# A change to a kernel

A Trainium2 kernel in Tile. Each change is traced through the code before it is run; then its result is given, and at the end why.

## The inputs

From the reference program:

~~~python
D_MODEL = 1024
BATCH = 1
SEQ = 512
DEPTH = 1
DEC_BATCH = 8
DEC_SEQ = 4
PAST_LEN = 4096
PAGE_SIZE = 128
N_META = 16
D_MIX = D_MODEL
D_MLSTM = D_MIX // 2
D_LRU = D_MIX - D_MLSTM
MLSTM_HEADS = 4
MLSTM_HEAD_DIM = D_MLSTM // MLSTM_HEADS
LRU_BLOCKS = 8
LRU_BLOCK_DIM = D_LRU // LRU_BLOCKS
CONV_WIDTH = 4
LRU_C = 8.0
CHUNK = 64
D_FF = ((8 * D_MODEL // 3 + 127) // 128) * 128
EPS = 1e-6
SPLITS = [D_MLSTM, 2 * D_MLSTM, 3 * D_MLSTM, 4 * D_MLSTM, 4 * D_MLSTM + MLSTM_HEADS,
          4 * D_MLSTM + 2 * MLSTM_HEADS, 4 * D_MLSTM + 2 * MLSTM_HEADS + D_LRU]
D_IN = 4 * D_MLSTM + 2 * MLSTM_HEADS + 2 * D_LRU
kernel_name = "hymba_mlstm_rglru_macaron_step"
~~~

## The kernel

This version passes the check below. Parts that the changes do not touch are left out, as marked.

~~~python
from contextlib import ExitStack
import concourse.bass as bass
import concourse.tile as tile
from concourse import mybir
from concourse._compat import with_exitstack
F32 = mybir.dt.float32
F32R = mybir.dt.float32r
AF = mybir.ActivationFunctionType
ALU = mybir.AluOpType
PSUM = bass.MemoryType.PSUM
P = 128
KD = 8
KF = 22
T = 560
C16 = 16
TQ = T - C16
NP = 528
NB = 8
H = 4
EPS = 1e-6
NEG = -1e30
G1, GM, G2, GF = 0, 8, 16, 24
# ... lines 23 to 28 left out
GL = 68
CS = 72
# ... lines 31 to 33 left out
WO = (0, 512, 912, 1184, 1328, 1344)
WTOT = 1376
T0 = (16, 128, 256, 384, 512)
KROWS = (128, 128, 128, 128, 16, 32)
# ... lines 38 to 40 left out
def hymba_step(ctx, tc, xT, wgu1, wdn1, win, wout, wgu2, wdn2, consts, small, c0t, wrg,
# ... lines 42 to 44 left out
    cst = ctx.enter_context(tc.tile_pool(name="cst", bufs=1))
    xsp = ctx.enter_context(tc.tile_pool(name="xsp", bufs=1))
    wp = ctx.enter_context(tc.tile_pool(name="wp", bufs=3))
    tp = ctx.enter_context(tc.tile_pool(name="tp", bufs=5))
    psm = ctx.enter_context(tc.tile_pool(name="psm", bufs=3, space=PSUM))
    psa = ctx.enter_context(tc.tile_pool(name="psa", bufs=2, space=PSUM))
    chunks = []
    def ff_chunks(wgu, wdn):
        for f in range(KF):
            chunks.append((wgu[f, 0], 1024))
            chunks.append((wgu[f, 1], 1024))
        for d in range(KD):
            for c, n in ((0, 1024), (1024, 1024), (2048, 768)):
                chunks.append((wdn[d, :, c:c + n], n))
    ff_chunks(wgu1, wdn1)
    for i in range(25):
        chunks.append((win[i], 1024))
    for d in range(KD):
        chunks.append((wout[d], 1024))
    ff_chunks(wgu2, wdn2)
# ... lines 65 to 93 stand in the diff
    def mm_tile(name="ps"):
        return psm.tile([P, 2, 512], F32, tag="mm", name=name)
    def aux_tile(name="aux"):
        return psa.tile([P, 512], F32, tag="aux", name=name)
    def halves(ap, n):
# ... lines 99 to 110 stand in the diff
    for n in (1024, 512, 128, 1):
        one_m[n] = cst.tile([P, P], F32, name=f"ones{n}")
# ... lines 113 to 134 stand in the diff
        def __init__(self, gcol, c0):
# ... lines 136 to 209 stand in the diff
    act, dve, pool, pe = nc.scalar, nc.vector, nc.gpsimd, nc.tensor
    C, X, sm, om, osm, one_m = e["C"], e["X"], e["sm"], e["om"], e["osm"], e["one_m"]
    nm, n2 = e["nm"], e["n2"]
    mm_tile, aux_tile, halves = e["mm_tile"], e["aux_tile"], e["halves"]
# ... lines 214 to 219 stand in the diff
    pool.memset(ident, 0.0)
    pool.affine_select(out=ident, in_=ident, compare_op=ALU.not_equal, fill=1.0, base=0,
                       pattern=[[-1, P]], channel_multiplier=1)
    cmask = mp.tile([P, P], F32, name="cmask")
    pool.memset(cmask, 0.0)
    pool.affine_select(out=cmask, in_=cmask, compare_op=ALU.is_ge, fill=NEG, base=0,
                       pattern=[[1, P]], channel_multiplier=-1)
    smask = mp.tile([32, NB, 4], F32, name="smask")
    pool.memset(smask, 0.0)
    pool.affine_select(out=smask, in_=smask, compare_op=ALU.is_ge, fill=NEG, base=0,
# ... lines 230 to 245 stand in the diff
    pool.memset(keep[:, NP:].rearrange("p (a b) -> p a b", b=4)[:, :, 0:1], 0.0)
    lam = C[:, LAM:LAM + 4]
    lc = mp.tile([P, 8, 4], F32, name="lc")
    ab, ex, sp, nsp4, sp2, hba, hbx, lt = (lc[:, i, :] for i in range(8))
    act.activation(ab, lam, AF.Abs)
    act.activation(ex, ab, AF.Exp, scale=-1.0)
    log1p_series(dve, mp, ex, lt)
# ... lines 253 to 263 left out
        for hf in range(2):
            nc.scalar.dma_start(wrg[64 * hf:64 * hf + 64, g, :, 64 * hf:64 * hf + 64], e["wrg"][g, hf])
    ps = mm_tile("pgate")
# ... lines 267 to 275 left out
    dve.tensor_scalar(ig, ig, sm[:, 0:1], None, op0=ALU.add)
    act.activation(t2, gf, AF.Identity)
    dve.tensor_scalar(t2, t2, sm[:, 1:2], None, op0=ALU.add)
    act.activation(t1, t2, AF.Abs)
    act.activation(t1, t1, AF.Exp, scale=-1.0)
    act.activation(t1, t1, AF.Ln, bias=1.0)
    dve.scalar_tensor_tensor(lf, t2, 0.0, t1, op0=ALU.min, op1=ALU.subtract)
    def seq(ap, j):
        return ap[:, NP:T].rearrange("p (b j) -> p b j", j=4)[:, :, j]
# ... lines 285 to 291 stand in the diff
    dve.tensor_tensor_scan(mrow, d0, d1, 0.0, op0=ALU.add, op1=ALU.max)
    dve.tensor_tensor_scan(beta, keep, lf, 0.0, op0=ALU.mult, op1=ALU.add)
    A, Bc, E, WS = row("A"), row("Bc"), row("E"), row("WS")
    dve.tensor_tensor(A, beta, mrow, op=ALU.subtract)
    dve.tensor_tensor(Bc, ig, beta, op=ALU.subtract)
    act.activation(E, mrow, AF.Exp, scale=-1.0)
    dve.tensor_scalar(E, E, 1e17, None, op0=ALU.min)
    act.activation(E, E, AF.Square, scale=EPS ** 0.5)
    Wi = mp.tile([H, NB, 4], F32, name="Wi")
# ... lines 301 to 309 stand in the diff
    tot = beta[:, 0:384].rearrange("p (a b) -> p a b", b=P)[:, :, P - 1:P]
    dve.tensor_tensor(blk3(R1[:, :384], 3), blk3(Bc[:, :384], 3), tot.to_broadcast([H, 3, P]), op=ALU.add)
    dve.tensor_tensor(blk3(R23[:, :256], 2), blk3(R1[:, :256], 2),
                      tot[:, 1:3].to_broadcast([H, 2, P]), op=ALU.add)
    dve.tensor_scalar(R23[:, 256:384], R23[:, 0:128], beta[:, 383:384], None, op0=ALU.add)
    al = A[:, NP - 1:NP]
    dve.tensor_scalar(WS[:, 0:128], R23[:, 256:384], al, None, op0=ALU.add)
# ... lines 317 to 354 stand in the diff
        return ps
    def evac(ps, c0, scale=None, name="z"):
        n = (T - c0) // 2
        o = slot(name)
        ov, rv = halves(o[:, :T - c0], n), halves(r[:, c0:], n)
        if scale is None:
            dve.tensor_tensor(ov, ps[:, :, :n], rv, op=ALU.mult)
        else:
            dve.scalar_tensor_tensor(ov, ps[:, :, :n], scale, rv, op0=ALU.mult, op1=ALU.mult)
        return o
    hlru = [None] * 4
    lacc = mp.tile([P, TQ], F32, name="lacc")
# ... lines 367 to 381 stand in the diff
        xc = slot("xc")
        w = lambda j: C[:, CW + 4 * ct + j:CW + 4 * ct + j + 1]
# ... lines 384 to 389 stand in the diff
            for hf in range(2):
                pe.matmul(pz[:, hf, :292], wrg[:, g, ct, :], xc[:, hf * 292:hf * 292 + 292], start=True, stop=True)
            t = slot("th")
            act.activation(halves(t[:, :U], 292), pz[:, :, :292], AF.Tanh, bias=hb[:, ct:ct + 1], scale=0.5)
            th.append(t[:, :U])
        tr, ti = th
        a0, tt = slot("a0")[:, :U], slot("tt")[:, :U]
        act.activation(a0, tr, AF.Exp, bias=nsp4[:, ct:ct + 1], scale=nsp4[:, ct:ct + 1])
        act.activation(tt, tr, AF.Tanh, bias=sp2[:, ct:ct + 1], scale=sp2[:, ct:ct + 1])
# ... lines 399 to 409 left out
        pool.tensor_copy(start(ti), C[:, H0 + 8 * ct:H0 + 8 * ct + 8])
        hs = slot("hs")
        dve.tensor_tensor_scan(hs[:, :U], a0, ti, 0.0, op0=ALU.mult, op1=ALU.add)
        hlru[ct] = hs
        pool.tensor_copy(osm[:, O_HP + ct:O_HP + ct + 1], hs[:, NP - 1:NP])
        pool.tensor_copy(osm[:, O_HS + 8 * ct:O_HS + 8 * ct + 8], smp(hs, 3, 4)[:, :, 0])
        sq = slot("lsq") if ct else lacc
        act.activation(sq[:, :512], hs[:, C16:NP], AF.Square)
# ... lines 418 to 454 stand in the diff
                           cmask.unsqueeze(1).to_broadcast([P, 3, P]), op=ALU.add)
        pool.tensor_copy(Am[:, 496:512], Ab[:, 496:512])
        pool.tensor_tensor(Am[:16, 512:528], Ab[:16, 496:512], cmask[:16, :16], op=ALU.add)
        pool.tensor_tensor(Am[:32, 528:560], Ab[:32, 512:544], smask.rearrange("p b j -> p (b j)"), op=ALU.add)
        W = mp.tile([P, WTOT], F32, tag="W", name="W")
        def wexp(o, n, src, c, rows=P):
# ... lines 461 to 473 stand in the diff
            pe.matmul(dst, ks, qs, start=True, stop=True)
        score(pA[:, 0, :512], 0)
# ... lines 476 to 589 stand in the diff
def log1p_series(dve, mp, x, out):
    s = mp.tile([P, 3, 4], F32, name="l1p")
    z, z2, acc = s[:, 0, :], s[:, 1, :], s[:, 2, :]
    dve.tensor_scalar(z, x, 2.0, None, op0=ALU.add)
# ... lines 594 to 597 left out
    dve.tensor_scalar(acc, z2, 0.0, 2.0 / (2 * n + 1), op0=ALU.mult, op1=ALU.add)
    for k in range(n - 1, -1, -1):
        dve.tensor_tensor(acc, acc, z2, op=ALU.mult)
        dve.tensor_scalar(acc, acc, 2.0 / (2 * k + 1), None, op0=ALU.add)
    dve.tensor_tensor(out, acc, z, op=ALU.mult)
def kernel(**inputs):
# ... lines 604 to 608 left out
    def ff(gate, up, down):
        g, u = (w[0].reshape(KD, P, KF, P).transpose(2, 1, 0, 3).reshape(KF, 1, P, 1024) for w in (gate, up))
        dn = down[0].reshape(KF, P, KD, P).transpose(2, 1, 0, 3).reshape(KD, P, KF * P)
        return f(np.concatenate([g, u], axis=1)), f(dn)
    x = np.concatenate([a["meta_tokens"], a["x_prompt"][0], a["x_sample"].reshape(32, 1024)], axis=0)
    wi = a["w_in"][0]
# ... lines 615 to 625 stand in the diff
        return v.reshape(n, P).T
    consts = np.concatenate([
        vec(a["g_ff1"], 8), vec(a["g_mix"], 8), vec(a["g_ff2"], 8), vec(a["g_final"], 8),
        a["conv_w"][0].reshape(4, 4, P).transpose(2, 1, 0).reshape(P, 16),
        vec(a["conv_b"], 4), vec(a["b_rg_a"], 4), vec(a["b_rg_x"], 4), vec(a["lru_lambda"], 4),
        vec(a["g_mlstm_out"], 4), vec(a["g_lru_out"], 4),
        a["state_conv"][0].reshape(NB, 3, 4, P).transpose(3, 2, 0, 1).reshape(P, 96),
        a["state_lru_h"][0].reshape(NB, 4, P).transpose(2, 1, 0).reshape(P, 32),
        a["state_mlstm_n"][0].transpose(2, 1, 0).reshape(P, 32)], axis=1)
    bg = a["b_gates"][0]
    small = np.concatenate([bg[0:4, None], bg[4:8, None], a["state_mlstm_m"][0].T], axis=1)
    c0t = a["state_mlstm_C"][0].transpose(1, 3, 0, 2)
# ... lines 638 to 640 left out
    arrays = dict(xT=x.T.reshape(KD, P, T), wgu1=wgu1, wdn1=wdn1, win=win, wout=wout, wgu2=wgu2, wdn2=wdn2,
                  consts=consts, small=small, c0t=c0t, wrg=wrg)
# ... lines 643 to 651 left out
    yt = got["y"].reshape(1024, TQ).T
# ... lines 653 to 665 left out
~~~

## The check

Each version is built for the chip and then run in the instruction-level simulator with its race detector on. The run must end, and the outputs must be finite and agree with the reference within bounds. A version can fail by a data race, a semaphore race, a deadlock, NaN or inf, wrong values, a read of memory that it has not written, or a refusal by the build. The simulator fills memory that was never written with NaN and refuses most reads of bytes that still belong to an earlier tile. Tile gives a tile its slot at its first write; tiles of one tag take their slots in the order in which the code first writes them, while other ready work may be reordered; a deadlock over slots is found when the kernel is built. The race detector takes semaphore waits and drains, with what follows from them, as order. Queue order serves between TensorE's matmuls and transposes, except in the row-tile case below; on another engine it does not order a compute instruction's write after an earlier compute instruction's read, whatever the distance. It also counts as data races, when nothing orders them, two engines on one PSUM bank and 32-partition quadrant, reads included; two matmuls from different row tiles of one tiling mode into one bank and quadrant; and two Pool instructions in which different Q7 cores both read or both write the same 16 partitions, the cores being counted from each operand's start partition. A wait on an engine's compute instruction covers its earlier compute instructions. Most reads of SBUF or PSUM bytes last written under another tensor's name are refused, padding included.

## Change 1, to the kernel above

~~~diff
--- before.py
+++ after.py
@@ -65,29 +65,35 @@
     ready = {}
     state = {"emit": 0, "use": 0}
     AHEAD = 2
-    def prep(i):
-        src, n = chunks[i]
+    def w_tiles(i):
         raw = wp.tile([P, 1024], F32, tag="raw", name="raw")
-        nc.sync.dma_start(raw[:, :n], src)
         hi = wp.tile([P, 1024], F32R, tag="hi", name="whi")
         lo = wp.tile([P, 1024], F32R, tag="lo", name="wlo")
-        act.copy(hi[:, :n], raw[:, :n])
-        dve.tensor_tensor(lo[:, :n], raw[:, :n], hi[:, :n], op=ALU.subtract)
         ready[i] = (hi, lo)
+        return raw, hi, lo
+    def w_part(i, t, c, n):
+        raw, hi, lo = t
+        nc.sync.dma_start(raw[:, c:c + n], chunks[i][0][:, c:c + n])
+        act.copy(hi[:, c:c + n], raw[:, c:c + n])
+        dve.tensor_tensor(lo[:, c:c + n], raw[:, c:c + n], hi[:, c:c + n], op=ALU.subtract)
+    def prep_to(i):
+        while state["emit"] <= min(i, len(chunks) - 1):
+            j = state["emit"]
+            w_part(j, w_tiles(j), 0, chunks[j][1])
+            state["emit"] += 1
     def next_w():
         i = state["use"]
         state["use"] += 1
-        while state["emit"] <= min(i + AHEAD, len(chunks) - 1):
-            prep(state["emit"])
-            state["emit"] += 1
+        prep_to(i + AHEAD)
         return ready.pop(i)
-    def split_mm(ps, w, ks, xh, xl, c0, first, last, k0=0):
+    def split_mm(ps, w, ks, xh, xl, c0, first, last, hfs=(0, 1), wk=None):
         wh, wl = w
         n = (T - c0) // 2
         for j, k in enumerate(ks):
-            ws = slice((j + k0) * P, (j + k0 + 1) * P)
+            kk = k if wk is None else wk[j]
+            ws = slice(kk * P, (kk + 1) * P)
             for i, (a, b) in enumerate(((wh, xh), (wh, xl), (wl, xh))):
-                for hf in range(2):
+                for hf in hfs:
                     pe.matmul(ps[:, hf, :n], a[:, ws], b[k][:, c0 + hf * n:c0 + hf * n + n],
                               start=first and j == 0 and i == 0,
                               stop=last and j == len(ks) - 1 and i == 2)
@@ -99,12 +105,7 @@
         return ap.rearrange("p (a b) -> p a b", a=2, b=n)
     X = cst.tile([P, KD, T], F32, name="X")
     C = cst.tile([P, NCONST], F32, name="C")
-    nc.sync.dma_start(X[:, 0, :], xT[0])
-    nc.scalar.dma_start(C, consts)
-    for d in range(1, KD):
-        nc.sync.dma_start(X[:, d, :], xT[d])
     sm = cst.tile([H, 10], F32, name="sm")
-    nc.scalar.dma_start(sm, small)
     eps_c = cst.tile([P, 1], F32, name="eps_c")
     pool.memset(eps_c, EPS)
     one_m = {}
@@ -113,22 +114,18 @@
         pool.memset(one_m[n], 1.0 / n)
     osm = cst.tile([P, NOUT], F32, name="osm")
     om = cst.tile([H, 9], F32, name="om")
+    dum = cst.tile([P, 1], F32, name="dum")
     def new_xs():
         hi = [xsp.tile([P, T], F32R, tag=f"xh{k}", name=f"xh{k}") for k in range(KD)]
         lo = [xsp.tile([P, T], F32R, tag=f"xl{k}", name=f"xl{k}") for k in range(KD)]
         return hi, lo
-    def rsqrt_into(r, ps, n, pool_):
-        w = r.shape[-1]
-        v = pool_(name="rv")[:, :w]
-        act.activation(halves(v, n), ps[:, :, :n], AF.Identity, bias=eps_c)
-        act.activation(r, v, AF.Abs_reciprocal_sqrt)
-        newton(r, v, pool_)
-    def newton(r, v, pool_):
-        w = r.shape[-1]
-        t = pool_(name="rn")[:, :w]
-        dve.scalar_tensor_tensor(t, r, -0.5, v, op0=ALU.mult, op1=ALU.mult)
-        dve.tensor_tensor(t, t, r, op=ALU.mult)
+    def newton(r, v, t, c=0.0):
+        dve.scalar_tensor_tensor(t, v, c, r, op0=ALU.add, op1=ALU.mult)
+        dve.scalar_tensor_tensor(t, t, -0.5, r, op0=ALU.mult, op1=ALU.mult)
         dve.scalar_tensor_tensor(r, t, 1.5, r, op0=ALU.add, op1=ALU.mult)
+    def rsqrt(r, v, t):
+        act.activation(r, v, AF.Abs_reciprocal_sqrt, bias=eps_c)
+        newton(r, v, t, EPS)
     def tmp(name="tmp"):
         return tp.tile([P, T], F32, tag="t", name=name)
     class Norm:
@@ -136,74 +133,171 @@
             self.g, self.c0 = gcol, c0
             self.acc = cst.tile([P, T], F32, tag="acc", name="acc")
             self.r = cst.tile([P, T], F32, tag="r", name="r")
-            if gcol != GF:
-                self.hi, self.lo = new_xs()
-        def add(self, d):
+            self.hi, self.lo = new_xs()
+        def split(self, d):
             c0 = self.c0
             x = X[:, d, c0:]
-            if self.g != GF:
-                g = C[:, self.g + d:self.g + d + 1]
-                act.activation(self.hi[d][:, c0:], x, AF.Identity, scale=g)
-                dve.scalar_tensor_tensor(self.lo[d][:, c0:], x, g, self.hi[d][:, c0:].bitcast(F32),
-                                         op0=ALU.mult, op1=ALU.subtract)
+            g = C[:, self.g + d:self.g + d + 1]
+            act.activation(self.hi[d][:, c0:], x, AF.Identity, scale=g)
+            dve.scalar_tensor_tensor(self.lo[d][:, c0:], x, g, self.hi[d][:, c0:].bitcast(F32),
+                                     op0=ALU.mult, op1=ALU.subtract)
+        def square(self, d):
+            c0 = self.c0
+            x = X[:, d, c0:]
             if d == 0:
                 act.activation(self.acc[:, c0:], x, AF.Square)
             else:
                 s = tmp("sq")
                 act.activation(s[:, c0:], x, AF.Square)
                 pool.tensor_tensor(self.acc[:, c0:], self.acc[:, c0:], s[:, c0:], op=ALU.add)
+        def add(self, d):
+            self.split(d)
+            self.square(d)
         def finish(self):
             c0 = self.c0
             n = (T - c0) // 2
-            ps = mm_tile("psn")
+            t = tmp("rn")
             for hf in range(2):
-                pe.matmul(ps[:, hf, :n], one_m[1024], self.acc[:, c0 + hf * n:c0 + hf * n + n],
-                          start=True, stop=True)
-            rsqrt_into(self.r[:, c0:], ps, n, tmp)
+                o = slice(c0 + hf * n, c0 + hf * n + n)
+                ps = aux_tile("psn")
+                pe.matmul(ps[:, :n], one_m[1024], self.acc[:, o], start=True, stop=True)
+                rsqrt(self.r[:, o], ps[:, :n], t[:, o])
             return self.r
-    def ffn(nrm, c0, after):
+    def ffn_up(nrm, c0, hh, hl, f, pg, pu, r):
         n = (T - c0) // 2
-        with tc.tile_pool(name="hp", bufs=1) as hp:
-            hh = [hp.tile([P, T], F32R, name=f"hh{f}") for f in range(KF)]
-            hl = [hp.tile([P, T], F32R, name=f"hl{f}") for f in range(KF)]
-            r = None
-            for f in range(KF):
-                pg, pu = mm_tile("pg"), mm_tile("pu")
-                split_mm(pg, next_w(), range(KD), nrm.hi, nrm.lo, c0, True, True)
-                if r is None:
-                    r = nrm.finish()
-                split_mm(pu, next_w(), range(KD), nrm.hi, nrm.lo, c0, True, True)
-                t, u = tmp("t"), tmp("u")
-                tv, uv, rv = t[:, c0:], u[:, c0:], r[:, c0:]
-                dve.tensor_tensor(halves(tv, n), pg[:, :, :n], halves(rv, n), op=ALU.mult)
-                act.activation(tv, tv, AF.Silu)
-                dve.tensor_tensor(halves(uv, n), pu[:, :, :n], halves(rv, n), op=ALU.mult)
-                dve.tensor_tensor(uv, uv, tv, op=ALU.mult)
-                act.copy(hh[f][:, c0:], uv)
-                dve.tensor_tensor(hl[f][:, c0:], uv, hh[f][:, c0:], op=ALU.subtract)
-            for d in range(KD):
-                ps = mm_tile("pd")
-                for c in range(3):
-                    ks = range(8 * c, min(8 * c + 8, KF))
-                    split_mm(ps, next_w(), ks, hh, hl, c0, c == 0, c == 2)
-                xv = halves(X[:, d, c0:], n)
-                dve.scalar_tensor_tensor(xv, ps[:, :, :n], 0.5, xv, op0=ALU.mult, op1=ALU.add)
-                after.add(d)
+        t, u = tmp("t"), tmp("u")
+        tv, uv, rv = t[:, c0:], u[:, c0:], r[:, c0:]
+        dve.tensor_tensor(halves(tv, n), pg[:, :, :n], halves(rv, n), op=ALU.mult)
+        act.activation(tv, tv, AF.Silu)
+        dve.tensor_tensor(halves(uv, n), pu[:, :, :n], halves(rv, n), op=ALU.mult)
+        dve.tensor_tensor(uv, uv, tv, op=ALU.mult)
+        act.copy(hh[f][:, c0:], uv)
+        dve.tensor_tensor(hl[f][:, c0:], uv, hh[f][:, c0:], op=ALU.subtract)
+    CK = [(0, 8), (8, 16), (16, 22)]
+    def down_mm(ps, w3, hh, hl, c0, hfs=(0, 1), ck=CK):
+        for c, (a, b) in enumerate(ck):
+            w = next_w() if w3 is None else w3[c]
+            split_mm(ps, w, range(a, b), hh, hl, c0, a == 0, b == KF, hfs, range(b - a))
+    def h_tiles(hp):
+        return ([hp.tile([P, T], F32R, name=f"hh{f}") for f in range(KF)],
+                [hp.tile([P, T], F32R, name=f"hl{f}") for f in range(KF)])
+    def resid(ps, d, c0, hfs=(0, 1)):
+        n = (T - c0) // 2
+        xv = halves(X[:, d, c0:], n)[:, hfs[0]:hfs[-1] + 1]
+        dve.scalar_tensor_tensor(xv, ps[:, hfs[0]:hfs[-1] + 1, :n], 0.5, xv, op0=ALU.mult, op1=ALU.add)
     n1 = Norm(G1, 0)
-    for d in range(KD):
-        n1.add(d)
-    nm = Norm(GM, 0)
-    ffn(n1, 0, nm)
+    nc.sync.dma_start(X[:, 0, :], xT[0])
+    nc.scalar.dma_start(C, consts)
+    wt = [w_tiles(i) for i in range(3)]
+    state["emit"] = 3
+    with tc.tile_pool(name="hp1", bufs=1) as hp:
+        hh, hl = h_tiles(hp)
+        p3 = [mm_tile("pg"), mm_tile("pu"), mm_tile("pg")]
+        have_x, have_w, done = -1, [0, 0, 0], [0, 0, 0]
+        for kind, j in (("w", 0), ("x", 0), ("x", 1), ("w", 1), ("x", 2), ("w", 2), ("x", 3), ("w", 0), ("x", 4),
+                        ("w", 1), ("x", 5), ("w", 2), ("x", 6), ("x", 7)):
+            if kind == "w":
+                w_part(j, wt[j], have_w[j] * P, 512)
+                have_w[j] += 4
+            else:
+                if j:
+                    nc.sync.dma_start(X[:, j, :], xT[j])
+                n1.split(j)
+                have_x = j
+            for i in range(3):
+                ks = range(done[i], min(have_x + 1, have_w[i]))
+                if ks:
+                    split_mm(p3[i], ready[i], ks, n1.hi, n1.lo, 0, ks[0] == 0, ks[-1] == KD - 1)
+                    done[i] = ks[-1] + 1
+        nc.scalar.dma_start(sm, small)
+        for i in range(3):
+            next_w()
+        for d in range(KD):
+            n1.square(d)
+        r = None
+        for f in range(KF):
+            pg, pu = (p3[0], p3[1]) if f == 0 else (p3[2] if f == 1 else mm_tile("pg"), mm_tile("pu"))
+            if f > 1:
+                split_mm(pg, next_w(), range(KD), n1.hi, n1.lo, 0, True, True)
+            if f > 0:
+                split_mm(pu, next_w(), range(KD), n1.hi, n1.lo, 0, True, True)
+            else:
+                r = n1.finish()
+            ffn_up(n1, 0, hh, hl, f, pg, pu, r)
+        nm = Norm(GM, 0)
+        for d in range(KD):
+            ps = mm_tile("pd")
+            down_mm(ps, None, hh, hl, 0)
+            resid(ps, d, 0)
+            nm.add(d)
     n2 = Norm(G2, C16)
     mixer(tc, dict(locals()))
-    ffn_after = Norm(GF, C16)
-    ffn(n2, C16, ffn_after)
-    r = ffn_after.finish()
-    for d in range(KD):
-        yt = tmp("yt")
-        dve.scalar_tensor_tensor(yt[:, :TQ], X[:, d, C16:], C[:, GF + d:GF + d + 1], r[:, C16:],
-                                 op0=ALU.mult, op1=ALU.mult)
-        nc.sync.dma_start(y[d], yt[:, :TQ])
+    with tc.tile_pool(name="hp2", bufs=1) as hp:
+        hh, hl = h_tiles(hp)
+        r = None
+        for f in range(KF):
+            pg, pu = mm_tile("pg"), mm_tile("pu")
+            split_mm(pg, next_w(), range(KD), n2.hi, n2.lo, C16, True, True)
+            if r is None:
+                r = n2.finish()
+            split_mm(pu, next_w(), range(KD), n2.hi, n2.lo, C16, True, True)
+            ffn_up(n2, C16, hh, hl, f, pg, pu, r)
+        act.activation(dum, eps_c, AF.Abs_reciprocal_sqrt)
+        acc = cst.tile([P, T], F32, tag="acc", name="acc")
+        rf = cst.tile([P, T], F32, tag="r", name="rf")
+        g = [C[:, GF + d:GF + d + 1] for d in range(KD)]
+        def out_square(d, hf):
+            x, o = X[:, d, C16 + 272 * hf:C16 + 272 * hf + 272], slice(272 * hf, 272 * hf + 272)
+            if d == 0:
+                act.activation(acc[:, o], x, AF.Square)
+            else:
+                s = tmp("sq")
+                act.activation(s[:, :272], x, AF.Square)
+                if d == KD - 1:
+                    act.activation(x, x, AF.Identity, scale=g[d])
+                    return s
+                pool.tensor_tensor(acc[:, o], acc[:, o], s[:, :272], op=ALU.add)
+            act.activation(x, x, AF.Identity, scale=g[d])
+        for d in range(KD - 2):
+            ps = mm_tile("pd")
+            down_mm(ps, None, hh, hl, C16)
+            resid(ps, d, C16)
+            for hf in range(2):
+                out_square(d, hf)
+        nx = len(chunks) - 3
+        prep_to(nx - 1)
+        wh, wl = new_xs()
+        w7, ck7 = [], []
+        for c, (a, b) in enumerate(CK):
+            raw = wp.tile([P, 1024], F32, tag="raw", name="raw")
+            nc.sync.dma_start(raw[:, :(b - a) * P], chunks[nx + c][0])
+            for k in range(a, b, 4):
+                n = min(4, b - k)
+                src = raw[:, (k - a) * P:(k - a + n) * P]
+                hi, lo = wh[len(w7)], wl[len(w7)]
+                act.copy(hi[:, :n * P], src)
+                dve.tensor_tensor(lo[:, :n * P], src, hi[:, :n * P], op=ALU.subtract)
+                w7.append((hi, lo))
+                ck7.append((k, k + n))
+        w67 = ([ready.pop(nx - 3 + i) for i in range(3)], w7)
+        pd = [mm_tile("pd6"), mm_tile("pd7")]
+        for hf in range(2):
+            for j in range(2):
+                down_mm(pd[j], w67[j], hh, hl, C16, (hf,), (CK, ck7)[j])
+                resid(pd[j], KD - 2 + j, C16, (hf,))
+                last = out_square(KD - 2 + j, hf)
+            ps = aux_tile("psf")
+            o = slice(272 * hf, 272 * hf + 272)
+            pe.matmul(ps[:, :272], one_m[1024], acc[:, o], start=True, stop=False)
+            pe.matmul(ps[:, :272], one_m[1024], last[:, :272], start=False, stop=True)
+            rsqrt(rf[:, o], ps[:, :272], tmp("rn")[:, :272])
+            for d in range(KD):
+                x = X[:, d, C16 + 272 * hf:C16 + 272 * hf + 272]
+                eng = pool if d in (2, 5) else dve
+                eng.tensor_tensor(x, x, rf[:, o], op=ALU.mult)
+            for a, b in ((0, 4), (4, 8)):
+                nc.sync.dma_start(y[a:b, :, o].rearrange("d p t -> p d t"),
+                                  X[:, a:b, C16 + 272 * hf:C16 + 272 * hf + 272])
 @with_exitstack
 def mixer(ctx, tc, e):
     nc = tc.nc
@@ -214,6 +308,7 @@
     next_w, split_mm, newton = e["next_w"], e["split_mm"], e["newton"]
     eps_c = e["eps_c"]
     mp = ctx.enter_context(tc.tile_pool(name="mix", bufs=1))
+    dp = ctx.enter_context(tc.tile_pool(name="rows", bufs=1, space=bass.MemoryType.DRAM))
     def slot(name="slot"):
         return mp.tile([P, 592], F32, tag="s", name=name, bufs=24)
     ident = mp.tile([P, P], F32, name="ident")
@@ -230,16 +325,14 @@
                        pattern=[[4, NB], [1, 4]], channel_multiplier=-1)
     pool.affine_select(out=smask, in_=smask, compare_op=ALU.is_ge, fill=NEG, base=0,
                        pattern=[[-4, NB], [0, 4]], channel_multiplier=1)
-    seqm = mp.tile([32, NB], F32, name="seqm")
+    seqm = mp.tile([96, NB], F32, name="seqm")
     pool.memset(seqm, 1.0)
-    pool.affine_select(out=seqm, in_=seqm, compare_op=ALU.is_ge, fill=0.0, base=0,
-                       pattern=[[-4, NB]], channel_multiplier=1)
-    pool.affine_select(out=seqm, in_=seqm, compare_op=ALU.is_ge, fill=0.0, base=3,
-                       pattern=[[4, NB]], channel_multiplier=-1)
-    sel = mp.tile([H, H, P], F32, name="sel")
-    pool.memset(sel, 0.0)
-    pool.affine_select(out=sel, in_=sel, compare_op=ALU.not_equal, fill=1.0, base=0,
-                       pattern=[[-1, H], [0, P]], channel_multiplier=1)
+    for i in range(3):
+        sl = seqm[32 * i:32 * i + 32]
+        pool.affine_select(out=sl, in_=sl, compare_op=ALU.is_ge, fill=0.0, base=0,
+                           pattern=[[-4, NB]], channel_multiplier=1)
+        pool.affine_select(out=sl, in_=sl, compare_op=ALU.is_ge, fill=0.0, base=3,
+                           pattern=[[4, NB]], channel_multiplier=-1)
     keep = mp.tile([H, T], F32, name="keep")
     pool.memset(keep, 1.0)
     pool.memset(keep[:, 0:512].rearrange("p (a b) -> p a b", b=128)[:, :, 0:1], 0.0)
@@ -285,7 +378,7 @@
     m0 = sm[:, 2:10]
     d0, d1, mrow, beta = row("d0"), row("d1"), row("mrow"), row("beta")
     dve.tensor_copy(d0, lf)
-    pool.memset(seq(d0, 0), NEG)
+    dve.memset(seq(d0, 0), NEG)
     dve.tensor_copy(d1, ig)
     dve.tensor_tensor(seq(d1, 0), seq(lf, 0), m0, op=ALU.add)
     dve.tensor_tensor(seq(d1, 0), seq(d1, 0), seq(ig, 0), op=ALU.max)
@@ -301,9 +394,13 @@
     dve.tensor_tensor(Wi, A[:, NP:T].rearrange("p (b j) -> p b j", j=4),
                       m0.unsqueeze(2).to_broadcast([H, NB, 4]), op=ALU.add)
     act.activation(Wi, Wi, AF.Exp)
+    rows = dp.tile([3, H, TQ], F32, name="rows")
+    nc.sync.dma_start(rows[0], A[:, C16:])
+    nc.sync.dma_start(rows[1], E[:, C16:])
+    nc.sync.dma_start(rows[2, :, :32], Wi.rearrange("p b j -> p (b j)"))
     dve.tensor_copy(om[:, 0:1], mrow[:, NP - 1:NP])
     dve.tensor_copy(om[:, 1:9], seq(mrow, 3))
-    nc.scalar.dma_start(e["o_m"], om)
+    nc.sync.dma_start(e["o_m"], om)
     def blk3(ap, n):
         return ap.rearrange("p (a b) -> p a b", a=n, b=P)
     R1, R23 = row("R1"), row("R23")
@@ -317,38 +414,44 @@
     dve.tensor_scalar(WS[:, 128:256], R23[:, 128:256], al, None, op0=ALU.add)
     dve.tensor_scalar(WS[:, 256:384], R1[:, 256:384], al, None, op0=ALU.add)
     dve.tensor_scalar(WS[:, 384:NP], Bc[:, 384:NP], al, None, op0=ALU.add)
-    dve.tensor_tensor(WS[:, NP:T].rearrange("p (b j) -> p b j", j=4),
+    ws3 = mp.tile([H, 3, 32], F32, name="ws3")
+    dve.tensor_tensor(ws3[:, 0, :].rearrange("p (b j) -> p b j", j=4),
                       Bc[:, NP:T].rearrange("p (b j) -> p b j", j=4),
                       seq(A, 3).unsqueeze(2).to_broadcast([H, NB, 4]), op=ALU.add)
+    dve.tensor_copy(ws3[:, 1:3, :], ws3[:, 0:1, :].to_broadcast([H, 2, 32]))
     PAIR = {(0, 1): 4, (0, 2): 5, (0, 3): 6, (1, 2): 7, (1, 3): 8, (2, 3): 9}
     col = mp.tile([P, 18, H], F32, name="col")
-    pc = aux_tile("pcol")
-    def to_col(i, src):
-        n = src.shape[-1]
-        pe.matmul(pc[:n, i * H:i * H + H], src, ident[:H, :H], start=True, stop=True)
-    for b in range(4):
-        to_col(b, Bc[:, b * P:b * P + P])
-        to_col(10 + b, WS[:, b * P:b * P + P])
-    to_col(4, R1[:, 0:128])
-    to_col(7, R1[:, 128:256])
-    to_col(9, R1[:, 256:384])
-    to_col(5, R23[:, 0:128])
-    to_col(8, R23[:, 128:256])
-    to_col(6, R23[:, 256:384])
-    to_col(14, Bc[:, 512:NP])
-    to_col(15, WS[:, 512:NP])
-    to_col(16, Bc[:, NP:T])
-    to_col(17, WS[:, NP:T])
-    flat = col.rearrange("p a h -> p (a h)")
-    dve.tensor_copy(flat[:, 0:14 * H], pc[:, 0:14 * H])
-    dve.tensor_copy(flat[:16, 14 * H:16 * H], pc[:16, 14 * H:16 * H])
-    dve.tensor_copy(flat[:32, 16 * H:18 * H], pc[:32, 16 * H:18 * H])
-    act.activation(flat[:, 10 * H:14 * H], flat[:, 10 * H:14 * H], AF.Exp)
-    act.activation(flat[:16, 15 * H:16 * H], flat[:16, 15 * H:16 * H], AF.Exp)
-    act.activation(flat[:32, 17 * H:18 * H], flat[:32, 17 * H:18 * H], AF.Exp)
-    wm = mp.tile([32, H, NB], F32, name="wm")
-    for h in range(H):
-        dve.tensor_scalar(wm[:, h, :], seqm, col[:32, 17, h:h + 1], None, op0=ALU.mult)
+    wm = mp.tile([96, H, NB], F32R, name="wm")
+    def columns():
+        pc = aux_tile("pcol")
+        def to_col(i, src):
+            n = src.shape[-1]
+            pe.matmul(pc[:n, i * H:i * H + H], src, ident[:H, :H], start=True, stop=True)
+        for b in range(4):
+            to_col(b, Bc[:, b * P:b * P + P])
+            to_col(10 + b, WS[:, b * P:b * P + P])
+        to_col(4, R1[:, 0:128])
+        to_col(7, R1[:, 128:256])
+        to_col(9, R1[:, 256:384])
+        to_col(5, R23[:, 0:128])
+        to_col(8, R23[:, 128:256])
+        to_col(6, R23[:, 256:384])
+        to_col(14, Bc[:, 512:NP])
+        to_col(15, WS[:, 512:NP])
+        to_col(16, Bc[:, NP:T])
+        to_col(17, ws3.rearrange("p a b -> p (a b)"))
+        flat = col.rearrange("p a h -> p (a h)")
+        dve.tensor_copy(flat[:, 0:10 * H], pc[:, 0:10 * H])
+        dve.tensor_copy(flat[:16, 14 * H:15 * H], pc[:16, 14 * H:15 * H])
+        dve.tensor_copy(flat[:32, 16 * H:17 * H], pc[:32, 16 * H:17 * H])
+        act.activation(flat[:, 10 * H:14 * H], pc[:, 10 * H:14 * H], AF.Exp)
+        act.activation(flat[:16, 15 * H:16 * H], pc[:16, 15 * H:16 * H], AF.Exp)
+        act.activation(flat[:96, 17 * H:18 * H], pc[:96, 17 * H:18 * H], AF.Exp)
+        wsp = mp.tile([96, H], F32R, name="wsp")
+        dve.tensor_copy(wsp, col[:96, 17, :])
+        dve.tensor_tensor(wsp[64:96, :], col[64:96, 17, :], wsp[64:96, :].bitcast(F32), op=ALU.subtract)
+        dve.tensor_tensor(wm, wsp.bitcast(F32).unsqueeze(2).to_broadcast([96, H, NB]),
+                          seqm.unsqueeze(1).to_broadcast([96, H, NB]), op=ALU.mult)
     def proj(c0):
         ps = mm_tile("pz")
         split_mm(ps, next_w(), range(KD), nm.hi, nm.lo, c0, True, True)
@@ -367,15 +470,16 @@
     U = 584
     def smp(ap, j0, j1):
         return ap[:, 531:587].rearrange("p (b j) -> p b j", j=7)[:, :, j0:j1]
-    def lru(ct, ps):
+    def lru(ct):
+        ps = proj(0)
         xp = slot("xp")
         pool.memset(xp[:, 0:3], 0.0)
+        pool.tensor_copy(smp(xp, 0, 3),
+                         C[:, CS + 24 * ct:CS + 24 * ct + 24].rearrange("p (b j) -> p b j", j=3))
         dve.tensor_tensor(xp[:, 3:283], ps[:, 0, :280], r[:, :280], op=ALU.mult)
         dve.tensor_tensor(xp[:, 283:531], ps[:, 1, :248], r[:, 280:NP], op=ALU.mult)
         dve.tensor_tensor(smp(xp, 3, 7), ps[:, 1, 248:280].rearrange("p (b j) -> p b j", j=4),
                           r[:, NP:T].rearrange("p (b j) -> p b j", j=4), op=ALU.mult)
-        pool.tensor_copy(smp(xp, 0, 3),
-                         C[:, CS + 24 * ct:CS + 24 * ct + 24].rearrange("p (b j) -> p b j", j=3))
         pool.tensor_copy(osm[:, O_CP + 3 * ct:O_CP + 3 * ct + 3], xp[:, 528:531])
         pool.tensor_copy(osm[:, O_CS + 24 * ct:O_CS + 24 * ct + 24].rearrange("p (b j) -> p b j", j=3),
                          smp(xp, 4, 7))
@@ -384,6 +488,8 @@
         dve.tensor_scalar(xc[:, :U], xp[:, 0:U], w(0), C[:, CB + ct:CB + ct + 1], op0=ALU.mult, op1=ALU.add)
         for j in range(1, 4):
             dve.scalar_tensor_tensor(xc[:, :U], xp[:, j:j + U], w(j), xc[:, :U], op0=ALU.mult, op1=ALU.add)
+        yield
+        yield
         th = []
         for g, hb in ((0, hba), (1, hbx)):
             pz = mm_tile("prg")
@@ -418,37 +524,22 @@
         act.activation(sq[:, 512:TQ].rearrange("p (b j) -> p b j", j=4), smp(hs, 0, 4), AF.Square)
         if ct:
             pool.tensor_tensor(lacc, lacc, sq[:, :TQ], op=ALU.add)
-    for ct in range(4):
-        lru(ct, proj(0))
-    def bcast(dst_n, src, name):
-        ps = mm_tile(name)
-        n = dst_n // 2
-        return ps, n
     hn = [None] * H
-    def head_load(h):
-        d = {}
-        d["c0"] = mp.tile([P, NB, P], F32, tag="c0", name="c0", bufs=2)
-        nc.scalar.dma_start(d["c0"], e["c0t"][h])
-        d["k"] = evac(proj(0), 0, 128 ** -0.5, "kT")
-        d["q"] = evac(proj(C16), C16, None, "qT")
-        d["v"] = evac(proj(0), 0, None, "vT")
-        return d
-    def head(h, d):
-        kT, qT, vT, c0 = d["k"], d["q"], d["v"], d["c0"]
-        pa = mm_tile("pa")
-        for hf in range(2):
-            pe.matmul(pa[:, hf, :272], sel[:, h, :], A[:, C16 + hf * 272:C16 + hf * 272 + 272], start=True, stop=True)
-        Ab = slot("Ab")
-        act.copy(halves(Ab[:, :TQ], 272), pa[:, :, :272])
-        pe_ = mm_tile("pe")
-        for hf in range(2):
-            pe.matmul(pe_[:, hf, :272], sel[:, h, :], E[:, C16 + hf * 272:C16 + hf * 272 + 272], start=True, stop=True)
-        Eb = slot("Eb")
-        act.copy(halves(Eb[:, :TQ], 272), pe_[:, :, :272])
-        pw = aux_tile("pw")
-        pe.matmul(pw[:, :32], sel[:, h, :], Wi.rearrange("p b j -> p (b j)"), start=True, stop=True)
+    def head(h):
+        c0 = mp.tile([P, NB, P], F32, tag="c0", name="c0", bufs=2)
+        nc.scalar.dma_start(c0, e["c0t"][h])
+        Ab, Eb = slot("Ab"), slot("Eb")
         Wb = mp.tile([P, NB, 4], F32, tag="Wb", name="Wb", bufs=2)
-        act.copy(Wb.rearrange("p b j -> p (b j)"), pw[:, :32])
+        nc.sync.dma_start(Ab[:, :TQ], rows[0, h].partition_broadcast(P))
+        nc.sync.dma_start(Eb[:, :TQ], rows[1, h].partition_broadcast(P))
+        nc.sync.dma_start(Wb.rearrange("p b j -> p (b j)"), rows[2, h, :32].partition_broadcast(P))
+        kT = evac(proj(0), 0, 128 ** -0.5, "kT")
+        yield
+        qT = evac(proj(C16), C16, None, "qT")
+        yield
+        vT = evac(proj(0), 0, None, "vT")
+        if h == 0:
+            columns()
         Am = slot("Am")
         pool.tensor_tensor(Am[:, 0:112], Ab[:, 0:112], cmask[:, 16:128], op=ALU.add)
         pool.tensor_tensor(blk3(Am[:, 112:496], 3), blk3(Ab[:, 112:496], 3),
@@ -461,13 +552,16 @@
             act.activation(W[:rows, o:o + n], src[:rows], AF.Exp, bias=col[:rows, c, h:h + 1])
         for i in range(4):
             for j in range(i, 4):
-                a = T0[j] if j > i or i else C16
                 a = max(C16, 128 * j)
                 b = 128 * (j + 1) if j < 3 else NP
                 wexp(WO[i] + a - T0[i], b - a, (Am if i == j else Ab)[:, a - C16:b - C16], i if i == j else PAIR[i, j])
         wexp(WO[4], 16, Am[:, 512:528], 14, 16)
         wexp(WO[5], 32, Am[:, 528:560], 16, 32)
-        pA, pB = mm_tile("pA"), mm_tile("pB")
+        kv3 = mp.tile([P, 2, 3, 32], F32, tag="kv3", name="kv3", bufs=2)
+        pool.tensor_copy(kv3[:, 0], kT[:, NP:T].unsqueeze(1).to_broadcast([P, 3, 32]))
+        pool.tensor_copy(kv3[:, 1], vT[:, NP:T].unsqueeze(1).to_broadcast([P, 3, 32]))
+        yield
+        pA, pB = mm_tile("pA"), aux_tile("pB")
         def score(dst, i):
             ks = kT[:, 128 * i:128 * i + KROWS[i]] if i < 4 else kT[:, 512:NP] if i == 4 else kT[:, NP:T]
             qs = qT[:, T0[i] - C16:512] if i < 5 else qT[:, 512:TQ]
@@ -476,114 +570,174 @@
         score(pA[:, 1, :400], 1)
         score(pA[:16, 1, 400:416], 4)
         score(pA[:32, 1, 416:448], 5)
-        score(pB[:, 0, 0:272], 2)
-        score(pB[:, 0, 272:416], 3)
-        for rows, src, o, n in ((P, pA[:, 0, :512], 0, 512), (P, pA[:, 1, :400], 512, 400),
-                                (P, pB[:, 0, :416], 912, 416), (16, pA[:16, 1, 400:416], 1328, 16),
-                                (32, pA[:32, 1, 416:448], 1344, 32)):
-            dve.tensor_tensor(W[:rows, o:o + n], src, W[:rows, o:o + n], op=ALU.mult)
-        K = mp.tile([P, 6, P], F32, tag="K", name="K", bufs=2)
-        V = mp.tile([P, 6, 132], F32, tag="V", name="V", bufs=2)
+        score(pB[:, 0:272], 2)
+        score(pB[:, 272:416], 3)
+        for rws, src, o, n in ((P, pA[:, 0, :512], 0, 512), (P, pA[:, 1, :400], 512, 400),
+                               (P, pB[:, :416], 912, 416), (16, pA[:16, 1, 400:416], 1328, 16),
+                               (32, pA[:32, 1, 416:448], 1344, 32)):
+            dve.tensor_tensor(W[:rws, o:o + n], src, W[:rws, o:o + n], op=ALU.mult)
+        D = slot("D")
+        pool.tensor_tensor(D[:, 112:512], W[:, 112:512], W[:, 512:912], op=ALU.add)
+        pool.tensor_tensor(D[:, 240:512], D[:, 240:512], W[:, 912:1184], op=ALU.add)
+        pool.tensor_tensor(D[:, 368:512], D[:, 368:512], W[:, 1184:1328], op=ALU.add)
+        pool.tensor_tensor(D[:16, 496:512], D[:16, 496:512], W[:16, 1328:1344], op=ALU.add)
+        K = mp.tile([P, 5, P], F32, tag="K", name="K", bufs=1)
+        V = mp.tile([P, 5, 132], F32, tag="V", name="V", bufs=2)
+        V5 = mp.tile([32, P], F32, tag="V5", name="V5", bufs=2)
+        K5s = mp.tile([96, P], F32R, tag="K5s", name="K5s", bufs=2)
+        V5s = mp.tile([96, P], F32R, tag="V5s", name="V5s", bufs=2)
+        v5w = mp.tile([96, P], F32, tag="v5w", name="v5w", bufs=1)
         pool.memset(V[:, :, 128:129], 1.0)
-        for src, dst in ((vT, V), (kT, K)):
-            pt = mm_tile("pt")
+        for src, dst, j in ((vT, V, 1), (kT, K, 0)):
+            pt, pt2 = aux_tile("pt"), aux_tile("pt2")
             for i in range(4):
-                pe.transpose(pt[:, 0, 128 * i:128 * i + 128], src[:, 128 * i:128 * i + 128], ident)
-            pe.transpose(pt[:16, 1, 0:128], src[:, 512:NP], ident)
-            pe.transpose(pt[:32, 1, 128:256], src[:, NP:T], ident)
-            act.copy(dst[:, 0:4, :P], blk3(pt[:, 0, :], 4))
-            act.copy(dst[:16, 4, :P], pt[:16, 1, 0:128])
-            act.copy(dst[:32, 5, :P], pt[:32, 1, 128:256])
+                pe.transpose(pt[:, 128 * i:128 * i + 128], src[:, 128 * i:128 * i + 128], ident)
+            pe.transpose(pt2[:16, 0:128], src[:, 512:NP], ident)
+            pe.transpose(pt2[:96, 128:256], kv3[:, j].rearrange("p a b -> p (a b)"), ident)
+            act.copy(dst[:, 0:4, :P], blk3(pt, 4))
+            act.copy(dst[:16, 4, :P], pt2[:16, 0:128])
+            if j:
+                act.copy(V5, pt2[:32, 128:256])
+                act.activation(v5w, pt2[:96, 128:256], AF.Identity, scale=col[:96, 17, h:h + 1])
+                act.copy(V5s, v5w)
+                dve.tensor_tensor(V5s[64:96], v5w[64:96], V5s[64:96].bitcast(F32), op=ALU.subtract)
+            else:
+                act.copy(K5s, pt2[:96, 128:256])
+                dve.tensor_tensor(K5s[32:64], pt2[32:64, 128:256], K5s[32:64].bitcast(F32), op=ALU.subtract)
+        Vm = mp.tile([96, NB, P], F32R, tag="Vm", name="Vm")
+        dve.tensor_tensor(Vm, V5s.bitcast(F32).unsqueeze(1).to_broadcast([96, NB, P]),
+                          seqm.unsqueeze(2).to_broadcast([96, NB, P]), op=ALU.mult)
+        yield
         qw = mp.tile([P, NB, 4], F32, tag="qw", name="qw", bufs=2)
         qn = mp.tile([P, NB, 4], F32, tag="qn", name="qn", bufs=2)
         pool.tensor_tensor(qw, qT[:, 512:TQ].rearrange("p (b j) -> p b j", j=4), Wb, op=ALU.mult)
         n0 = C[:, N0 + 8 * h:N0 + 8 * h + 8]
         pool.tensor_tensor(qn, qw, n0.unsqueeze(2).to_broadcast([P, NB, 4]), op=ALU.mult)
-        pn, pd = mm_tile("pn"), mm_tile("pd")
-        for ps, lhs in ((pn, lambda i: V[:KROWS[i], i, :P]), (pd, lambda i: one_m[1][:KROWS[i], :])):
-            for i in range(5):
-                a = T0[i] - C16
-                pe.matmul(ps[:, 0, a:512], lhs(i), W[:KROWS[i], WO[i]:WO[i] + 512 - a], start=i == 0, stop=i == 4)
-            pe.matmul(ps[:, 1, 0:32], lhs(5), W[:32, WO[5]:WO[5] + 32], start=True, stop=False)
+        pn, pd = mm_tile("pn"), aux_tile("pden")
+        for i in range(5):
+            a = T0[i] - C16
+            pe.matmul(pn[:, 0, a:512], V[:KROWS[i], i, :P], W[:KROWS[i], WO[i]:WO[i] + 512 - a],
+                      start=i == 0, stop=i == 4)
+        pe.matmul(pn[:, 1, 0:32], V5, W[:32, WO[5]:WO[5] + 32], start=True, stop=False)
         for b in range(NB):
             pe.matmul(pn[:, 1, 4 * b:4 * b + 4], c0[:, b, :], qw[:, b, :], start=False, stop=b == NB - 1)
-        pe.matmul(pd[:, 1, 0:32], one_m[1], qn.rearrange("p b j -> p (b j)"), start=False, stop=True)
+        pe.matmul(pd[:, 0:112], one_m[1], W[:, 0:112], start=True, stop=True)
+        pe.matmul(pd[:, 112:512], one_m[1], D[:, 112:512], start=True, stop=True)
+        pe.matmul(pn[:, 1, 64:96], one_m[1][:32, :], W[:32, WO[5]:WO[5] + 32], start=True, stop=False)
+        pe.matmul(pn[:, 1, 64:96], one_m[1], qn.rearrange("p b j -> p (b j)"), start=False, stop=True)
         sq, dd, rs = slot("sq"), slot("dd"), slot("rs")
         act.activation(sq[:, :512], pn[:, 0, :], AF.Square)
         act.activation(sq[:, 512:TQ], pn[:, 1, :32], AF.Square)
-        pv = mm_tile("pv")
-        for hf in range(2):
-            pe.matmul(pv[:, hf, :272], one_m[128], sq[:, hf * 272:hf * 272 + 272], start=True, stop=True)
-        act.activation(dd[:, :512], pd[:, 0, :], AF.Square, scale=EPS ** 0.5)
-        act.activation(dd[:, 512:TQ], pd[:, 1, :32], AF.Square, scale=EPS ** 0.5)
+        act.activation(dd[:, :512], pd, AF.Square, scale=EPS ** 0.5)
+        act.activation(dd[:, 512:TQ], pn[:, 1, 64:96], AF.Square, scale=EPS ** 0.5)
         dve.tensor_tensor(dd[:, :TQ], dd[:, :TQ], Eb[:, :TQ], op=ALU.max)
-        dve.tensor_tensor(halves(dd[:, :TQ], 272), pv[:, :, :272], halves(dd[:, :TQ], 272), op=ALU.add)
+        dve.tensor_tensor(K[:, 0:4, :], K[:, 0:4, :], col[:, 10:14, h:h + 1].to_broadcast([P, 4, P]), op=ALU.mult)
+        dve.tensor_scalar(K[:16, 4, :], K[:16, 4, :], col[:16, 15, h:h + 1], None, op0=ALU.mult)
+        yield
+        pv = aux_tile("pv")
+        pe.matmul(pv, one_m[128], sq[:, 0:512], start=True, stop=True)
+        pe.matmul(pn[:, 1, 128:160], one_m[128], sq[:, 512:TQ], start=True, stop=True)
+        dve.tensor_tensor(dd[:, :512], pv, dd[:, :512], op=ALU.add)
+        dve.tensor_tensor(dd[:, 512:TQ], pn[:, 1, 128:160], dd[:, 512:TQ], op=ALU.add)
         act.activation(rs[:, :TQ], dd[:, :TQ], AF.Abs_reciprocal_sqrt)
-        newton(rs[:, :TQ], dd[:, :TQ], slot)
+        newton(rs[:, :TQ], dd[:, :TQ], slot("nt")[:, :TQ])
         g = gh2[:, h:h + 1]
         o = slot("hn")
         dve.scalar_tensor_tensor(o[:, :512], pn[:, 0, :], g, rs[:, :512], op0=ALU.mult, op1=ALU.mult)
         dve.scalar_tensor_tensor(o[:, 512:TQ], pn[:, 1, :32], g, rs[:, 512:TQ], op0=ALU.mult, op1=ALU.mult)
         hn[h] = o
-        Vm = mp.tile([32, NB, P], F32, tag="Vm", name="Vm")
-        for b in range(NB):
-            act.activation(Vm[:, b, :], V[:32, 5, :P], AF.Identity, scale=wm[:, h, b:b + 1])
+        yield
         px = mm_tile("px")
         for hf in range(2):
-            pe.matmul(px[:, hf, :], K[:32, 5, :], Vm[:, 4 * hf:4 * hf + 4, :].rearrange("p b e -> p (b e)"),
+            pe.matmul(px[:, hf, :], K5s, Vm[:, 4 * hf:4 * hf + 4, :].rearrange("p b e -> p (b e)"),
                       start=True, stop=True)
         pool.tensor_tensor(c0, c0, Wb[:, :, 3:4].to_broadcast([P, NB, P]), op=ALU.mult)
         cf = c0.rearrange("p (a b) e -> p a (b e)", a=2)
         dve.tensor_tensor(cf, cf, px, op=ALU.add)
         nc.sync.dma_start(e["o_cs"][h], c0)
         py = aux_tile("py")
-        pe.matmul(py[:, 256:264], K[:32, 5, :], wm[:, h, :], start=True, stop=True)
+        pe.matmul(py[:, 256:264], K5s, wm[:, h, :], start=True, stop=True)
         ns = osm[:, O_NS + 8 * h:O_NS + 8 * h + 8]
         dve.tensor_tensor(ns, n0, Wb[:, :, 3], op=ALU.mult)
         dve.tensor_tensor(ns, ns, py[:, 256:264], op=ALU.add)
-        dve.tensor_tensor(K[:, 0:4, :], K[:, 0:4, :], col[:, 10:14, h:h + 1].to_broadcast([P, 4, P]), op=ALU.mult)
-        dve.tensor_scalar(K[:16, 4, :], K[:16, 4, :], col[:16, 15, h:h + 1], None, op0=ALU.mult)
         for i in range(5):
             pe.matmul(py[:, 0:129], K[:KROWS[i], i, :], V[:KROWS[i], i, 0:129], start=i == 0, stop=i == 4)
         cp = mp.tile([P, P], F32, tag="cp", name="cp", bufs=2)
         act.copy(cp, py[:, :P])
         dve.tensor_copy(osm[:, O_NP + h:O_NP + h + 1], py[:, P:P + 1])
-        nc.scalar.dma_start(e["o_cp"][h], cp)
-    prev = head_load(0)
-    for h in range(H):
-        nxt = head_load(h + 1) if h + 1 < H else None
-        head(h, prev)
-        prev = nxt
-    nc.scalar.dma_start(e["o_small"], osm)
+        nc.sync.dma_start(e["o_cp"][h], cp)
+    yg = [None] * 4
+    def gate_lru(ct):
+        o = evac(proj(C16), C16, None, "yg")
+        act.activation(o[:, :TQ], o[:, :TQ], AF.Gelu_apprx_tanh)
+        yg[ct] = o
+        yield
     mix = [None] * 8
-    for h in range(H):
+    def norm_lru():
+        pl, px = aux_tile("pl"), aux_tile("pl2")
+        pe.matmul(pl, one_m[512], lacc[:, :512], start=True, stop=True)
+        pe.matmul(px[:, :32], one_m[512], lacc[:, 512:TQ], start=True, stop=True)
+        rl, t = slot("rl"), slot("rlt")
+        act.activation(rl[:, :512], pl, AF.Abs_reciprocal_sqrt, bias=eps_c)
+        act.activation(rl[:, 512:TQ], px[:, :32], AF.Abs_reciprocal_sqrt, bias=eps_c)
+        newton(rl[:, :512], pl, t[:, :512], EPS)
+        newton(rl[:, 512:TQ], px[:, :32], t[:, 512:TQ], EPS)
+        for ct in range(4):
+            hs = hlru[ct]
+            g = C[:, GL + ct:GL + ct + 1]
+            lh = slot("lh")
+            dve.scalar_tensor_tensor(lh[:, :512], hs[:, C16:NP], g, rl[:, :512], op0=ALU.mult, op1=ALU.mult)
+            dve.scalar_tensor_tensor(lh[:, 512:TQ].rearrange("p (b j) -> p b j", j=4), smp(hs, 0, 4), g,
+                                     rl[:, 512:TQ].rearrange("p (b j) -> p b j", j=4), op0=ALU.mult, op1=ALU.mult)
+            o = yg[ct]
+            dve.tensor_tensor(o[:, :TQ], o[:, :TQ], lh[:, :TQ], op=ALU.mult)
+            mix[4 + ct] = o
+    def gate_head(h):
         o = evac(proj(C16), C16, None, "o")
         act.activation(o[:, :TQ], o[:, :TQ], AF.Tanh, scale=0.5)
         dve.scalar_tensor_tensor(o[:, :TQ], o[:, :TQ], 1.0, hn[h][:, :TQ], op0=ALU.add, op1=ALU.mult)
         mix[h] = o
-    pl = mm_tile("pl")
-    for hf in range(2):
-        pe.matmul(pl[:, hf, :272], one_m[512], lacc[:, hf * 272:hf * 272 + 272], start=True, stop=True)
-    rl = slot("rl")[:, :TQ]
-    e["rsqrt_into"](rl, pl, 272, slot)
+        yield
+    later = []
+    def step(task=None, n=1):
+        for i in range(n):
+            if task is not None:
+                later.append(task)
+                next(task, None)
+            for t in list(later):
+                if t is not task and next(t, later) is later:
+                    later.remove(t)
+    for h in range(H):
+        t = head(h)
+        next(t)
+        for old in list(later):
+            if next(old, later) is later:
+                later.remove(old)
+        for i in range(2):
+            next(t)
+            for old in list(later):
+                if next(old, later) is later:
+                    later.remove(old)
+        later.append(t)
+        step(lru(h))
     for ct in range(4):
-        hs = hlru[ct]
-        g = C[:, GL + ct:GL + ct + 1]
-        lh = slot("lh")
-        dve.scalar_tensor_tensor(lh[:, :512], hs[:, C16:NP], g, rl[:, :512], op0=ALU.mult, op1=ALU.mult)
-        dve.scalar_tensor_tensor(lh[:, 512:TQ].rearrange("p (b j) -> p b j", j=4), smp(hs, 0, 4), g,
-                                 rl[:, 512:TQ].rearrange("p (b j) -> p b j", j=4), op0=ALU.mult, op1=ALU.mult)
-        o = evac(proj(C16), C16, None, "yg")
-        act.activation(o[:, :TQ], o[:, :TQ], AF.Gelu_apprx_tanh)
-        dve.tensor_tensor(o[:, :TQ], o[:, :TQ], lh[:, :TQ], op=ALU.mult)
-        mix[4 + ct] = o
+        step(gate_lru(ct))
+    while later:
+        step()
+    nc.sync.dma_start(e["o_small"], osm)
+    for h in range(H):
+        step(gate_head(h))
+        if h == 0:
+            norm_lru()
+    step()
     mh, ml = e["new_xs"]()
-    for k in range(8):
+    order = [4, 5, 6, 7, 0, 1, 2, 3]
+    for k in order:
         act.copy(mh[k][:, C16:], mix[k][:, :TQ])
         dve.tensor_tensor(ml[k][:, C16:], mix[k][:, :TQ], mh[k][:, C16:], op=ALU.subtract)
     for d in range(KD):
         ps = mm_tile("po")
-        split_mm(ps, next_w(), range(8), mh, ml, C16, True, True)
+        split_mm(ps, next_w(), order, mh, ml, C16, True, True)
         xv = halves(X[:, d, C16:], 272)
         dve.tensor_tensor(xv, ps[:, :, :272], xv, op=ALU.add)
         n2.add(d)
@@ -615,11 +769,11 @@
     gates = np.zeros((1024, P), wi.dtype)
     gates[:, 0:4] = wi[:, 2048:2052]
     gates[:, 32:36] = wi[:, 2052:2056]
-    tiles = [gates] + [wi[:, 2056 + P * c:2056 + P * c + P] for c in range(4)]
+    tiles = [gates]
     for h in range(4):
-        tiles += [wi[:, o + P * h:o + P * h + P] for o in (512, 0, 1024)]
+        tiles += [wi[:, o + P * h:o + P * h + P] for o in (512, 0, 1024, 2056)]
+    tiles += [wi[:, 2568 + P * c:2568 + P * c + P] for c in range(4)]
     tiles += [wi[:, 1536 + P * h:1536 + P * h + P] for h in range(4)]
-    tiles += [wi[:, 2568 + P * c:2568 + P * c + P] for c in range(4)]
     win = np.stack(tiles).reshape(25, KD, P, P).transpose(0, 2, 1, 3).reshape(25, P, 1024)
     wout = a["w_out"][0].reshape(KD, P, KD, P).transpose(2, 1, 0, 3).reshape(KD, P, 1024)
     def vec(v, n):
~~~

### Trace

1. The hunks in order.
- Weight prep: `prep` becomes `w_tiles`/`w_part`/`prep_to`; tags raw, hi, lo (3 each). `split_mm` gains `hfs`, `wk`.
- Loads of X, C, sm move; `dum` is added; `newton`/`rsqrt` are rewritten to read PSUM directly.
- `Norm` splits into `split`/`square`; `finish` uses aux banks.
- The first FFN starts with three open mm tiles; the second FFN's tail uses xh/xl slots for the last weights and scales X in place.
- Mixer: DRAM tile `rows`, `seqm` on 96 partitions, `ws3`, `columns()`, F32R `wm`.
- lru, head and gates become generators; new tiles kv3, D, V5, K5s, V5s, v5w.
- Host: `win` order.

2. Start-up. Is each of the three groups complete and started once? Events w0, x0: have_w=[4,0,0], have_x=0, so `ks=range(0,1)` for p3[0], `ks[0]==0`, start on j=0, i=0. x1 gives k=1. w1 gives p3[1] k=0..1. x2, w2, x3 bring all three to k=0..3. The second w0 finds have_w[0]=8 but `min(have_x+1, 8)`=4, so the range is empty. x4 gives p3[0] k=4; the second w1 gives p3[1] k=4; x7 ends all with `ks[-1]==7`. Columns read are k*128, below have_w*128, so they are written. Three mm tiles take 6 banks and aux takes 2: 8. At f=0 `finish` takes aux, not a fourth mm tile, and `ffn_up` frees p3[0] and p3[1] before the next pu. Chunk order g0, u0, g1 matches f=0, f=0, f=1. The three `next_w()` calls emit chunks 3 and 4 after the p3 matmuls that free slots 0 and 1. Closed.

3. Space with an FFN pool open. cst: X 17920, C 928, sm 64, eps 32, four ones 2048, osm about 736, om 64, dum 32, acc and r 4480, about 26304. xsp 16*2240=35840, wp 9*4096=36864, tp 11200, hp 44*2240=98560. Sum 208768, against about 208 KiB (the Trainium skill's SBUF page). It fits by about 4,000. In the mixer, the old K 6144, V 6336 and sel 2048 fall to K 2560 and V 5280, with V5, K5s, V5s at 1024 each, v5w 512, kv3 1536, ws3 384: smaller.

4. `newton`: t=(v+c)*r, then t*(-0.5)*r, then (t+1.5)*r. With v the PSUM mean and c=EPS this equals the former iteration on v+eps. Each DVE instruction has at most one PSUM input. ACT and DVE touch the same bank, but one result feeds the other, and Tile serialises same-bank pairs.

5. Generator order, by hand. h=0: S1 (k), S2 (q), S3 (v), then lru L1, then head 0 S4. h=1: S1, head 0 S5, lru 0 empty yield; S2, head 0 S6, lru 0 finishes; S3, head 0 S7; lru 1 L1, head 1 S4. h=3 leaves head 3 after S4; gate_lru 0..2 drive S5, S6, S7. Weight use is k, q, v, lru per head, then four at 2568, then four at 1536: the host `tiles` list has exactly that order, 1+16+8=25.

6. Can a slot tag deadlock? K and Vm have one buffer: head h ends S7 before head h+1 writes in S4. W has one: head h last reads it in S5, before head h+1's S3. c0 and Wb have two: head 0 ends before head 2's S1. Tag "s", 24 slots, around lru 2 L3: hn 3, hs 2, head 3's Ab, Eb, kT, qT 4, xc 1, and about eight lru temporaries: about 18. In norm_lru: yg 4, hs 4, hn 3, o 1, rl, rlt, lh: 15. PSUM: pn stays from S5 to S6 across one projection, 2 of 3; aux holds pt and pt2, 2 of 2, and both drain before the next pair. No cycle. Lines 399-409 are hidden, but the margin of slots is wide.

7. Denominator. D: block 1 starts at 128-16=112 with 400 columns (W 512:912); block 2 at 240 with 272; block 3 at 368 with 144; block 4 at 496 with 16 rows. The first matmul covers 0:112, the second 112:512 of D. All those bytes are written, and the sums equal the old five-matmul group.

8. pn bank 1: the group on 0:32 starts with V5, and c0 matmuls accumulate; then `start=True` on 64:96. Does that spoil 0:32? The Trainium skill's PSUM page says the flag clears bits, not data, and the first group has had its last add. 128:160 in S6 likewise follows 64:96. Tile orders the ACT reads against that PE write in the bank.

9. Split state update. K5s rows are hi, lo, hi; V5s rows hi, hi, lo. The product is hi*hi + lo*hi + hi*lo. `K5s[32:64]` and `pt2[32:64]` share a quadrant; `wsp[64:96]` and `col[64:96]` too. pt2[:96] comes from kv3's 96 columns; col[:96,17] comes from ws3. Moving and stationary are both F32R. In `py`, the later start at 0:129 leaves 256:264 intact.

10. `seqm`. The memset covers partitions 0-95; `affine_select` on `sl` starting at 32 and 64 puts other Q7 cores on partitions the memset wrote. Is that ordered? The Trainium skill's GPSIMD page says consecutive Pool instructions are no barrier and a completion wait is needed. Here the select reads and writes what the memset wrote, a tracked dependency on which Tile is to place the wait. The slices do not overlap each other, and the two selects of one slice use the same cores. DVE alone reads it afterwards. It closes on Tile's waits.

11. `rows`: three DMA writes, and reads of rows[0,h], rows[1,h] (544) and rows[2,h,:32] only, which are exactly the written parts. The tile is tracked, so the reads wait.

12. Tail. d=5's last `next_w` emits through nx-2, `prep_to(nx-1)` completes d=6's three chunks. d=7 needs six 512-column tiles, of eight available, in xh/xl after n2's last read. ck7 ends (20,22), so stop at b==22, and `wk` gives local indices. Each x is squared before scaling by g; `last` is the d=7 square and joins acc in one PSUM group. Pool gets only SBUF operands.

13. n2.hi shares slots with mh, so its first write must follow d=7's matmuls; other ready ACT work can be placed ahead of it, since weights and squares do not depend on it.

14. Forecast: no fault follows from the printed lines. The riskiest new access is the select at partition 32 of `seqm`, closed by the read-after-write edge on the memset; next is the slot rotation, closed by the order in step 5.

Verdict before the run: it passes the check (chance of passing: 77 in 100).

### Result

The version passed the check.

## Why change 1 passed

A near version deadlocked:

~~~text
DeadlockException: Deadlock detected!
Tile psn_388 (needed by I-389, InstMatmult from kernel.py::161) is waiting for a slot of tag 'mm' of pool 'psm' (bufs=3); all of that tag's slots are held by pg_165, pg_167, pu_166.
Tile whi_470 (needed by I-473, InstTensorCopy from kernel.py::77) is waiting for a slot of tag 'hi' of pool 'wp' (bufs=3); all of that tag's slots are held by whi_355, whi_361, whi_406.
Tile raw_641 (needed by I-644, InstDMACopy from kernel.py::76) is waiting for a slot of tag 'raw' (without tag= or offset=, a tile's tag is its name) of pool 'wp' (bufs=3); all of that tag's slots are held by raw_469, raw_523, raw_587.
[cut]
~~~

From that version to this one:

~~~diff
--- before.py
+++ after.py
@@ -157,10 +157,10 @@
             c0 = self.c0
             n = (T - c0) // 2
-            ps = mm_tile("psn")
+            t = tmp("rn")
             for hf in range(2):
-                pe.matmul(ps[:, hf, :n], one_m[1024], self.acc[:, c0 + hf * n:c0 + hf * n + n],
-                          start=True, stop=True)
-            t = tmp("rn")
-            rsqrt(halves(self.r[:, c0:], n), ps[:, :, :n], halves(t[:, c0:], n))
+                o = slice(c0 + hf * n, c0 + hf * n + n)
+                ps = aux_tile("psn")
+                pe.matmul(ps[:, :n], one_m[1024], self.acc[:, o], start=True, stop=True)
+                rsqrt(self.r[:, o], ps[:, :n], t[:, o])
             return self.r
     def ffn_up(nrm, c0, hh, hl, f, pg, pu, r):
~~~

The riskiest place is the new start-up. `p3 = [mm_tile("pg"), mm_tile("pu"), mm_tile("pg")]` opens all three slots of tag `mm`. They are read only in `ffn_up`, which multiplies by `r`, and `r` comes from `r = n1.finish()` at f = 0. So `finish` must not need an `mm` slot.

The line that keeps this right is `ps = aux_tile("psn")`. It takes tag `aux` of pool `psa` (bufs=2), which nothing else holds then. The two halves have 280 columns each, one aux tile per half, and `rsqrt` reads each one.

The near version wrote `ps = mm_tile("psn")`. Its message names the pair: `psn_388` waits for tag `mm`, held by `pg_165`, `pg_167`, `pu_166`, the three tiles of `p3`. Those wait for `r`, and `r` waits for `psn_388`, a cycle. The `whi_470` and `raw_641` lines are likely downstream, as weight chunks queue behind stalled matmuls.

The deciding rule is in the code (bufs=3) and the message: a slot is free only after its tile's last use, here the reads in `ffn_up`. The kernel before this change also took an `mm` tile in `finish`, but only `pg` had been written there, since the first matmul into `pu` comes after `finish`; that left two slots.

The trace in hindsight. The forecast was right. Step 2 decided it: "`finish` takes aux, not a fourth mm tile, and `ffn_up` frees p3[0] and p3[1] before the next pu". That is the fault which the near version's run shows.

Step 12 is false in "d=7 needs six 512-column tiles": five take 512 columns, and the sixth, (20,22), takes 256. The verdict does not depend on it.

Step 6 rested on left-out lines for "about eight lru temporaries". The pass settles that the 24 slots suffice, that the pools fit (step 3), and that the simulator accepts the `seqm` selects at partitions 32 and 64 (step 10). What a chip does with those is not run.

To carry over. When a change opens more accumulating tiles of one PSUM tag before their first reader, list what that reader still needs, and check that none of it takes a slot of the same tag unless the open tiles leave one free.
